# Expert-block hand-over in a mixture-of-experts layer: PSUM banks for turned rows, block-start table entry, and release of the weight staging buffers

A Trainium2 kernel in raw Bass, reviewed for correctness before it was run.

## The reference

~~~python
import math
import jax
import jax.numpy as jnp
from jax import lax
import numpy as np
D_MODEL = 1024
BATCH = 1
SEQ = 512
DEPTH = 1
DEC_BATCH = 8
DEC_SEQ = 1
PAST_LEN = 2048
PAGE_SIZE = 128
N_META = 16
GLA_HEADS = 4
GLA_DK = 64
GLA_DV = 128
GLA_LOWRANK = 16
GLA_GATE_TAU = 16.0
GLA_CHUNK = 64
SWA_HEADS = 8
SWA_KV_HEADS = 2
SWA_HEAD_DIM = 64
SWA_GROUP = SWA_HEADS // SWA_KV_HEADS
WINDOW = 128
SWA_BLOCK = 128
NUM_BUCKETS = 32
MAX_DISTANCE = 128
N_EXPERTS = 32
TOP_K = 4
D_FF = 1024
SWIGLU_ALPHA = 1.702
SWIGLU_LIMIT = 7.0
MOE_BLOCK = 128
RMS_EPS = 1e-6
GLA_QK = GLA_HEADS * GLA_DK
GLA_V = GLA_HEADS * GLA_DV
SWA_Q = SWA_HEADS * SWA_HEAD_DIM
SWA_KV = SWA_KV_HEADS * SWA_HEAD_DIM
MIX_WIDTH = GLA_V + SWA_Q
IN_SIZES = (GLA_QK, GLA_QK, GLA_V, GLA_V, GLA_LOWRANK, SWA_Q, SWA_KV, SWA_KV)
D_IN = GLA_QK * 2 + GLA_V * 2 + GLA_LOWRANK + SWA_Q + SWA_KV * 2
kernel_name = "hymba_gla_swa_sink_moe_step"
def _split_points(sizes):
    pts, acc = [], 0
    for s in sizes[:-1]:
        acc += s
        pts.append(acc)
    return pts
def rms_norm(x, g):
    xf = x.astype(jnp.float32)
    y = xf * lax.rsqrt(jnp.mean(xf * xf, axis=-1, keepdims=True) + RMS_EPS)
    return (y * g.astype(jnp.float32)).astype(x.dtype)
def t5_bucket(dist):
    n = jnp.maximum(dist, 0)
    max_exact = NUM_BUCKETS // 2
    nf = jnp.maximum(n, 1).astype(jnp.float32)
    large = max_exact + (jnp.log(nf / max_exact) / math.log(MAX_DISTANCE / max_exact)
                         * (NUM_BUCKETS - max_exact)).astype(jnp.int32)
    large = jnp.minimum(large, NUM_BUCKETS - 1)
    return jnp.where(n < max_exact, n, large)
def project_mixer_inputs(h, w_in, w_a_up, b_a):
    lead = h.shape[:-1]
    gq, gk, gv, gr, ga, sq, sk, sv = jnp.split(h @ w_in, _split_points(IN_SIZES), axis=-1)
    gq = gq.reshape(*lead, GLA_HEADS, GLA_DK) * (GLA_DK ** -0.5)
    gk = gk.reshape(*lead, GLA_HEADS, GLA_DK)
    gv = gv.reshape(*lead, GLA_HEADS, GLA_DV)
    log_a = jax.nn.log_sigmoid((ga @ w_a_up + b_a).astype(jnp.float32)) / GLA_GATE_TAU
    log_a = log_a.reshape(*lead, GLA_HEADS, GLA_DK)
    sq = sq.reshape(*lead, SWA_KV_HEADS, SWA_GROUP, SWA_HEAD_DIM)
    sk = sk.reshape(*lead, SWA_KV_HEADS, SWA_HEAD_DIM)
    sv = sv.reshape(*lead, SWA_KV_HEADS, SWA_HEAD_DIM)
    return gq, gk, gv, gr, log_a, sq, sk, sv
def gla_chunked(q, k, v, log_a, s0, chunk):
    B, L, H, dk = q.shape
    dv = v.shape[-1]
    nc = L // chunk
    def to_chunks(t):
        return t.astype(jnp.float32).reshape(B, nc, chunk, H, t.shape[-1]).transpose(1, 0, 3, 2, 4)
    qc, kc, vc = to_chunks(q), to_chunks(k), to_chunks(v)
    bc = jnp.cumsum(to_chunks(log_a), axis=-2)
    causal = jnp.tril(jnp.ones((chunk, chunk), jnp.float32))
    def step(S, inp):
        qi, ki, vi, bi = inp
        qt = qi * jnp.exp(bi)
        kt = ki * jnp.exp(-bi)
        A = jnp.einsum('bhtd,bhsd->bhts', qt, kt) * causal
        o = jnp.einsum('bhtd,bhde->bhte', qt, S) + jnp.einsum('bhts,bhse->bhte', A, vi)
        b_last = bi[..., -1:, :]
        S = jnp.exp(b_last[..., 0, :])[..., :, None] * S + jnp.einsum(
            'bhsd,bhse->bhde', ki * jnp.exp(b_last - bi), vi)
        return S, o
    S, o = lax.scan(step, s0.astype(jnp.float32), (qc, kc, vc, bc))
    o = o.transpose(1, 0, 3, 2, 4).reshape(B, L, H, dv)
    return o, S
def sink_attention(q, k, v, dist, valid, sinks, bias_table):
    s = jnp.einsum('...qhgd,...shd->...hgqs', q, k).astype(jnp.float32) * (SWA_HEAD_DIM ** -0.5)
    Qn, Kn = dist.shape
    bias = bias_table.astype(jnp.float32)[t5_bucket(dist)]
    bias = jnp.moveaxis(bias, -1, 0).reshape(SWA_KV_HEADS, SWA_GROUP, Qn, Kn)
    s = jnp.where(valid, s + bias, -jnp.inf)
    sink = sinks.astype(jnp.float32).reshape(SWA_KV_HEADS, SWA_GROUP, 1, 1)
    m = jnp.maximum(jnp.max(s, axis=-1, keepdims=True), sink)
    p = jnp.exp(s - m)
    p = p / (jnp.sum(p, axis=-1, keepdims=True) + jnp.exp(sink - m))
    return jnp.einsum('...hgqs,...shd->...qhgd', p.astype(v.dtype), v)
def swa_prompt(q, k, v, sinks, bias_table):
    B, L = q.shape[:2]
    nb = -(-L // SWA_BLOCK)
    pad = nb * SWA_BLOCK - L
    def pad_end(t):
        return jnp.pad(t, [(0, 0), (0, pad)] + [(0, 0)] * (t.ndim - 2))
    qb = pad_end(q).reshape(B, nb, SWA_BLOCK, SWA_KV_HEADS, SWA_GROUP, SWA_HEAD_DIM)
    kb = pad_end(k).reshape(B, nb, SWA_BLOCK, SWA_KV_HEADS, SWA_HEAD_DIM)
    vb = pad_end(v).reshape(B, nb, SWA_BLOCK, SWA_KV_HEADS, SWA_HEAD_DIM)
    def with_prev(t):
        prev = jnp.pad(t, [(0, 0), (1, 0), (0, 0), (0, 0), (0, 0)])[:, :-1]
        return jnp.concatenate([prev, t], axis=2)
    i = jnp.arange(SWA_BLOCK)[:, None]
    j = jnp.arange(2 * SWA_BLOCK)[None, :]
    dist = i - j + SWA_BLOCK
    blk = jnp.arange(nb)[:, None, None]
    key_exists = (blk * SWA_BLOCK - SWA_BLOCK + j[None]) >= 0
    valid = ((dist >= 0) & (dist < WINDOW))[None] & key_exists
    o = sink_attention(qb, with_prev(kb), with_prev(vb), dist, valid[:, None, None], sinks, bias_table)
    return o.reshape(B, nb * SWA_BLOCK, SWA_HEADS, SWA_HEAD_DIM)[:, :L]
def swa_sample(q, k, v, cache_k, cache_v, sinks, bias_table):
    S = q.shape[1]
    kk = jnp.concatenate([cache_k.astype(k.dtype), k], axis=1)
    vv = jnp.concatenate([cache_v.astype(v.dtype), v], axis=1)
    i = jnp.arange(S)[:, None]
    j = jnp.arange(WINDOW + S)[None, :]
    dist = i + WINDOW - j
    valid = (dist >= 0) & (dist < WINDOW)
    o = sink_attention(q, kk, vv, dist, valid, sinks, bias_table)
    return o.reshape(q.shape[0], S, SWA_HEADS, SWA_HEAD_DIM), kk[:, -WINDOW:], vv[:, -WINDOW:]
def combine_mixer_outputs(o_gla, gr, o_swa, g_gla_out, g_swa_out, w_out, dtype):
    lead = o_gla.shape[:-2]
    gate = jax.nn.silu(gr.astype(jnp.float32)).reshape(*lead, GLA_HEADS, GLA_DV)
    o_gla = (rms_norm(o_gla, g_gla_out) * gate).reshape(*lead, GLA_V)
    o_swa = rms_norm(o_swa.reshape(*lead, SWA_Q), g_swa_out)
    o = jnp.concatenate([o_gla.astype(dtype), o_swa.astype(dtype)], axis=-1)
    return o @ w_out
def mixer_prompt(h, mp, bias_table):
    w_in, w_a_up, b_a, g_gla_out, g_swa_out, sinks, w_out = mp
    gq, gk, gv, gr, log_a, sq, sk, sv = project_mixer_inputs(h, w_in, w_a_up, b_a)
    B, L = h.shape[:2]
    pad = (-L) % GLA_CHUNK
    def pad_front(t):
        return jnp.pad(t, [(0, 0), (pad, 0), (0, 0), (0, 0)])
    s0 = jnp.zeros((B, GLA_HEADS, GLA_DK, GLA_DV), jnp.float32)
    o_gla, s_new = gla_chunked(pad_front(gq), pad_front(gk), pad_front(gv), pad_front(log_a), s0, GLA_CHUNK)
    o_gla = o_gla[:, pad:]
    o_swa = swa_prompt(sq, sk, sv, sinks, bias_table)
    out = combine_mixer_outputs(o_gla, gr, o_swa, g_gla_out, g_swa_out, w_out, h.dtype)
    return out, s_new, sk[:, -WINDOW:], sv[:, -WINDOW:]
def mixer_sample(h, s0, cache_k, cache_v, mp, bias_table):
    w_in, w_a_up, b_a, g_gla_out, g_swa_out, sinks, w_out = mp
    gq, gk, gv, gr, log_a, sq, sk, sv = project_mixer_inputs(h, w_in, w_a_up, b_a)
    o_gla, s_new = gla_chunked(gq, gk, gv, log_a, s0, h.shape[1])
    o_swa, k_new, v_new = swa_sample(sq, sk, sv, cache_k, cache_v, sinks, bias_table)
    out = combine_mixer_outputs(o_gla, gr, o_swa, g_gla_out, g_swa_out, w_out, h.dtype)
    return out, s_new, k_new, v_new
def clamped_swiglu(hh):
    gate = jnp.minimum(hh[..., :D_FF], SWIGLU_LIMIT)
    lin = jnp.clip(hh[..., D_FF:], -SWIGLU_LIMIT, SWIGLU_LIMIT)
    return gate * jax.nn.sigmoid(SWIGLU_ALPHA * gate) * (lin + 1)
def moe_ffn(x2d, w_router, b_router, w_up, b_up, w_down, b_down):
    T, D = x2d.shape
    logits = (x2d @ w_router).astype(jnp.float32) + b_router.astype(jnp.float32)
    top_v, top_e = lax.top_k(logits, TOP_K)
    gates = jax.nn.softmax(top_v, axis=-1)
    n_slots = T * TOP_K
    slot_e = top_e.reshape(-1)
    slot_tok = jnp.repeat(jnp.arange(T, dtype=jnp.int32), TOP_K)
    slot_g = gates.reshape(-1)
    order = jnp.argsort(slot_e)
    e_sorted = slot_e[order]
    counts = jnp.bincount(slot_e, length=N_EXPERTS)
    padded = (counts + MOE_BLOCK - 1) // MOE_BLOCK * MOE_BLOCK
    pad_end = jnp.cumsum(padded)
    pad_start = pad_end - padded
    start = jnp.cumsum(counts) - counts
    dest = pad_start[e_sorted] + jnp.arange(n_slots) - start[e_sorted]
    n_blocks = -(-n_slots // MOE_BLOCK) + N_EXPERTS
    n_pad = n_blocks * MOE_BLOCK
    tok_of_slot = jnp.full((n_pad,), T, jnp.int32).at[dest].set(slot_tok[order])
    g_of_slot = jnp.zeros((n_pad,), jnp.float32).at[dest].set(slot_g[order])
    blk_e = jnp.minimum(jnp.searchsorted(pad_end, jnp.arange(n_blocks) * MOE_BLOCK, side='right'),
                        N_EXPERTS - 1)
    xs = jnp.concatenate([x2d, jnp.zeros((1, D), x2d.dtype)], axis=0)[tok_of_slot]
    xs = xs.reshape(n_blocks, MOE_BLOCK, D)
    def expert_block(args):
        xb, e = args
        hh = xb @ w_up[e] + b_up[e]
        return clamped_swiglu(hh) @ w_down[e] + b_down[e]
    ys = lax.map(expert_block, (xs, blk_e)).reshape(n_pad, D)
    ys = ys * g_of_slot[:, None].astype(ys.dtype)
    return jnp.zeros((T + 1, D), ys.dtype).at[tok_of_slot].add(ys)[:T]
def setup_inputs(seed: int = 0) -> dict:
    key = jax.random.key(seed)
    ks = iter(jax.random.split(key, 32))
    f32 = jnp.float32
    def nrm(shape, scale=1.0):
        return jax.random.normal(next(ks), shape, f32) * scale
    def gain(shape):
        return 1.0 + nrm(shape, 0.1)
    return {
        "x_prompt": nrm((BATCH, SEQ, D_MODEL)),
        "x_sample": nrm((DEC_BATCH, DEC_SEQ, D_MODEL)),
        "state_gla": nrm((DEPTH, DEC_BATCH, GLA_HEADS, GLA_DK, GLA_DV)),
        "cache_swa_k": nrm((DEPTH, DEC_BATCH, WINDOW, SWA_KV_HEADS, SWA_HEAD_DIM)),
        "cache_swa_v": nrm((DEPTH, DEC_BATCH, WINDOW, SWA_KV_HEADS, SWA_HEAD_DIM)),
        "meta_tokens": nrm((N_META, D_MODEL)),
        "rel_bias_table": nrm((NUM_BUCKETS, SWA_HEADS), 0.5),
        "g_mix": gain((DEPTH, D_MODEL)),
        "w_in": nrm((DEPTH, D_MODEL, D_IN), D_MODEL ** -0.5),
        "w_a_up": nrm((DEPTH, GLA_LOWRANK, GLA_QK), GLA_LOWRANK ** -0.5),
        "b_a": nrm((DEPTH, GLA_QK), 0.1),
        "g_gla_out": gain((DEPTH, GLA_DV)),
        "g_swa_out": gain((DEPTH, SWA_Q)),
        "attn_sinks": nrm((DEPTH, SWA_HEADS), 0.5),
        "w_out": nrm((DEPTH, MIX_WIDTH, D_MODEL), MIX_WIDTH ** -0.5),
        "g_ffn": gain((DEPTH, D_MODEL)),
        "w_router": nrm((DEPTH, D_MODEL, N_EXPERTS), D_MODEL ** -0.5),
        "b_router": nrm((DEPTH, N_EXPERTS), 0.01),
        "w_up": nrm((DEPTH, N_EXPERTS, D_MODEL, 2 * D_FF), D_MODEL ** -0.5),
        "b_up": nrm((DEPTH, N_EXPERTS, 2 * D_FF), 0.01),
        "w_down": nrm((DEPTH, N_EXPERTS, D_FF, D_MODEL), D_FF ** -0.5),
        "b_down": nrm((DEPTH, N_EXPERTS, D_MODEL), 0.01),
        "g_final": gain((D_MODEL,)),
    }
def reference(x_prompt, x_sample, state_gla, cache_swa_k, cache_swa_v, meta_tokens, rel_bias_table,
              g_mix, w_in, w_a_up, b_a, g_gla_out, g_swa_out, attn_sinks, w_out,
              g_ffn, w_router, b_router, w_up, b_up, w_down, b_down, g_final):
    B = x_prompt.shape[0]
    meta = jnp.broadcast_to(meta_tokens.astype(x_prompt.dtype)[None], (B, N_META, D_MODEL))
    xp = jnp.concatenate([meta, x_prompt], axis=1)
    xs = x_sample
    sp_list, kp_list, vp_list, ss_list, ks_list, vs_list = [], [], [], [], [], []
    for l in range(DEPTH):
        mp = (w_in[l], w_a_up[l], b_a[l], g_gla_out[l], g_swa_out[l], attn_sinks[l], w_out[l])
        mix_p, s_p, k_p, v_p = mixer_prompt(rms_norm(xp, g_mix[l]), mp, rel_bias_table)
        mix_s, s_s, k_s, v_s = mixer_sample(rms_norm(xs, g_mix[l]), state_gla[l], cache_swa_k[l],
                                            cache_swa_v[l], mp, rel_bias_table)
        xp = xp + mix_p
        xs = xs + mix_s
        if l == DEPTH - 1:
            xp = xp[:, N_META:]
        hp = rms_norm(xp, g_ffn[l])
        hs = rms_norm(xs, g_ffn[l])
        xp = xp + moe_ffn(hp.reshape(-1, D_MODEL), w_router[l], b_router[l], w_up[l], b_up[l],
                          w_down[l], b_down[l]).reshape(xp.shape)
        xs = xs + moe_ffn(hs.reshape(-1, D_MODEL), w_router[l], b_router[l], w_up[l], b_up[l],
                          w_down[l], b_down[l]).reshape(xs.shape)
        sp_list.append(s_p)
        kp_list.append(k_p)
        vp_list.append(v_p)
        ss_list.append(s_s)
        ks_list.append(k_s)
        vs_list.append(v_s)
    y_prompt = rms_norm(xp, g_final)
    y_sample = rms_norm(xs, g_final)
    new_state_gla_prompt = jnp.stack(sp_list)
    new_cache_swa_k_prompt = jnp.stack(kp_list)
    new_cache_swa_v_prompt = jnp.stack(vp_list)
    new_state_gla_sample = jnp.stack(ss_list)
    new_cache_swa_k_sample = jnp.stack(ks_list)
    new_cache_swa_v_sample = jnp.stack(vs_list)
    return (y_prompt, y_sample, new_state_gla_prompt, new_cache_swa_k_prompt, new_cache_swa_v_prompt,
            new_state_gla_sample, new_cache_swa_k_sample, new_cache_swa_v_sample)
_drawn_inputs = setup_inputs
def setup_inputs(seed=0):
    import zlib
    import numpy as np
    out = dict(_drawn_inputs(seed))
    spreads = {}
    factors = {'attn_sinks': 8.0, 'b_up': 8.0, 'b_down': 8.0}
    for name, (base, spread) in spreads.items():
        noise = np.random.default_rng([zlib.crc32(name.encode()), seed]).standard_normal(out[name].shape)
        drawn = base * np.exp(spread * noise) if base else spread * noise
        out[name] = jnp.asarray(drawn.astype(out[name].dtype))
    for name, factor in factors.items():
        out[name] = (out[name] * factor).astype(out[name].dtype)
    return out
~~~

## The kernel before

This version failed with a data race:

~~~text
PsumBankConflict: PSUM bank conflict (core 0): PE WRITE(ps) and the earlier Activation READ(ps) both use PSUM bank 5, partitions 0-31, and nothing orders them: the earlier instruction is Activation instruction #194 and engine PE is only synchronized with Activation instructions through #192. Two engines may not access one 2048-byte PSUM bank within the same 32-partition quadrant at the same time, reads included and whether or not their bytes overlap (here partitions 0-63 on Activation and 0-127 on PE): the bank is one single-ported RAM per partition and the hardware does not arbitrate. On trn2 the NEFF runs to completion and NRT reports TRAINIUM_NC_ERROR_TYPE_PSUM_COLLISION (NRT_EXEC_COMPLETED_WITH_ERR, code 1004), a colliding read can return corrupted data and a colliding Activation or DVE write is mostly dropped; measured for every pairing of a PE write, an Activation read or write and a DVE read or write in one block, clean across quadrants and across banks. Order the two with a semaphore wait, or put them on different banks. (neuron-cc's scheduler fences such pairs, in a pass concourse does not run; Tile serializes the accesses to each PSUM bank.)
Prior Instruction I-1582 : ACT Activation out=[dt.float32@xT_75_set+33024:[[512, 64], [1, 256]]] in=[dt.float32@ps_set+2624:[[4096, 64], [128, 4], [1, 64]], 0, 1, 0] func=ActivationFunctionType.Copy  update:S[xT_ready]+=4
[cut]
~~~

Parts that the change does not touch are left out, as marked.

~~~python
import math
from contextlib import ExitStack
import concourse.bass as bass
from concourse import mybir
F32 = mybir.dt.float32
F32R = mybir.dt.float32r
BF16 = mybir.dt.bfloat16
I32 = mybir.dt.int32
U32 = mybir.dt.uint32
ALU = mybir.AluOpType
ACT = mybir.ActivationFunctionType
AX = mybir.AxisListType.X
P = 128
D = 1024
KT = D // P
SEQ, META, NS = 512, 16, 8
SMALL = META + NS
PT = SEQ // P
NTILE = PT + 1
T = SMALL + SEQ
HALF = T // 2
TOK = SEQ + NS
GH, DK, DV, LOWRANK, CHUNK = 4, 64, 128, 16, 64
QH, KVH, HD, WIN = 8, 2, 64, 128
NE, TOPK, FF = 32, 4, 1024
ALPHA, LIMIT, EPS, TAU = 1.702, 7.0, 1e-6, 16.0
BUCKETS = 32
GQ, GK, GV = 0, GH * DK, 2 * GH * DK
GR = GV + GH * DV
GA = GR + GH * DV
SQ = GA + LOWRANK
SK = SQ + QH * HD
SV = SK + KVH * HD
DIN = SV + KVH * HD
MASKED = -1e30
SUB = 64
MAXBLK = NE + TOK * TOPK // SUB + 1
EARLY_TILES = PT
BLKS = MAXBLK + 3
EXTRA = (TOK - 1) // SUB
FAR = 65536.0
ROUND = 12582912.0
UNIT = 2048
COLS = D // 2 // 32
UPU, DNU = 8, 4
UPB = UPU + DNU
BY_LANDING = [3, 2, 0, 1, 4, 5, 6, 7]
STAGED = (UPU - 2, UPU - 1)
HF = D // 2
SQRT_HD = HD ** -0.5
NVEC = 2 * KT + 2
ROWS = 4
def moe_layer(nc, x_prompt, x_sample, state_gla, cache_k, cache_v, meta, bias_tab, g_mix, w_in, w_a_up, b_a,
              g_gla, g_swa, sinks, w_out, g_ffn, w_router, b_router, w_up, b_up, w_down, b_down, g_final,
              bucket_hot, y_p, y_s, st_p, ck_p, cv_p, st_s, ck_s, cv_s):
    xn_dram = nc.dram_tensor("expert_inputs", (TOK, D), F32, kind="Internal").ap()
    slot_dram = nc.dram_tensor("slot_outputs", (TOK * TOPK, D), F32, kind="Internal").ap()
    xn_halves = xn_dram.rearrange("t (h x) -> (t h) x", h=2)
    slot_halves = slot_dram.rearrange("s (h x) -> (s h) x", h=2)
    skew_dram = nc.dram_tensor("bias_rows", (P, QH * 3 * P), F32, kind="Internal").ap()
    rows = [SMALL] + [P] * PT
    cols = [(0, SMALL)] + [(SMALL + P * i, SMALL + P * (i + 1)) for i in range(PT)]
    with ExitStack() as ctx:
        def sem(name):
            return ctx.enter_context(nc.semaphore(name))
        base = (nc.sbuf_base + 31) // 32 * 32
        room = (nc.sbuf_usable_end - base) // 32 * 32
        ctx.enter_context(nc.sbuf_tensor("arena", [P, (room - 64) // 4], F32))
# ... lines 69 to 82 left out
        END = room - 64
        LOW = [RAW0 + UNIT * 4 * i for i in range(UPB)]
        HIGH = [HIGH0 + UNIT * 4 * i for i in range(6)]
        UP_AT = [HIGH[0], HIGH[1], LOW[10], LOW[11], LOW[0], LOW[1], LOW[2], LOW[3]]
        UP_STAGE_AT = [LOW[5], LOW[6]]
        DOWN_AT = [LOW[4], LOW[9], HIGH[2], HIGH[3]]
        DOWN_STAGE_AT = [LOW[7], LOW[8], HIGH[4], HIGH[5]]
        SLOTS_AT = UP_STAGE_AT + UP_AT[0:6]
# ... lines 91 to 122 left out
        R = Region(SPL0, HIGH0)
# ... lines 124 to 135 left out
        R = Region(DOWN_AT[0], DOWN_AT[0] + UNIT * 4)
# ... lines 137 to 139 left out
        R = Region(DOWN_AT[2], DOWN_AT[2] + 2 * UNIT * 4)
# ... lines 141 to 144 left out
        R = Region(LATE0, HIGH1)
# ... lines 146 to 151 left out
        SLOT_ORDER = [(1, 0), (1, 1), (2, 0), (2, 1), (4, 0), (3, 0), (3, 1), (4, 1)]
        ON_TENSOR = {2: (3,), 4: (2, 3)}
        SEEDED = (0, 3)
        LAST_ORDER = (0, 3, 1, 2, 4)
        def slot_pair(t, i):
            return unit(SLOTS_AT[SLOT_ORDER.index((t, i))]).rearrange("p (k n) -> p k n", k=2)
        R = Region(RAW0, SPL0)
# ... lines 159 to 165 left out
        R = Region(SPL0, KEEP0)
# ... lines 167 to 177 left out
        B = Region(gla0 + 3 * 2 * T * 4, R.at)
        skew_src = B("skew_src", [P, QH, 3 * P])
        ks_rows = R("ks_rows", [P, NTILE, 2, P])
        B = Region(R.at, R.at + NTILE * KVH * HD * 4)
# ... lines 182 to 184 left out
        B = Region(R.at, HIGH1)
# ... lines 186 to 227 left out
        B = Region(SPL0, SPL0 + KT * T * 4)
# ... lines 229 to 233 left out
        B = Region(gla0, gla0 + 3 * 2 * T * 4)
# ... lines 235 to 238 left out
        B = Region(RAW0, w_ab_end)
        w_out_sb = B("w_out_sb", [P, KT, D])
        xr = B("xr", [P, D])
        B = Region(w_c0, x_at)
# ... lines 243 to 252 left out
        B = Region(x_at + D * 4, SPL0)
# ... lines 254 to 266 left out
        B = Region(tables_at, SPL0 + KT * T * 4)
# ... lines 268 to 277 left out
        blocks_ahead = B("blocks_ahead", [NE, NE])
        blk_cols = B("blk_cols", [P, 8])
        early_pos = B("early_pos", [P, EARLY_TILES])
        early_pad = B("early_pad", [P, 1])
# ... lines 282 to 286 left out
        ps = ctx.enter_context(nc.psum_tensor("ps", [P, 8, 512], F32))
# ... lines 288 to 323 left out
        landed = [sem(f"landed{j}") for j in range(UPB)]
        rows_asked = weights_asked = sem("asked")
        up_used, dn_used = sem("up_used"), sem("dn_used")
        hit_ready, list_psum, idx_ready, gathered = sem("hit_ready"), sem("list_psum"), sem("idx_ready"), sem("gathered")
        dests_made, lists_psum, lists_ready = sem("dests_made"), sem("lists_psum"), sem("lists_ready")
# ... lines 329 to 334 left out
        y_ready, scattered = sem("y_ready"), sem("scattered")
        up_moved, FLANKS, down_moved, SCAN_SET = flanks, 2, scan_set, 3
        t_loaded, t_diags, t_pairs = [sem(f"t_loaded{t}") for t in range(NTILE)], sem("t_diags"), sem("t_pairs")
        t_rest_loaded, T_REST = ld_x, 32
# ... lines 339 to 345 left out
        COLP = ([("ga", w_a_cols, 0), ("sk", w_a_cols, SK - GA), ("z0", None, 0), ("z1", None, P)]
                + [(f"sq{j}", w_a_cols, SQ - GA + j * P) for j in range(4)]
                + [("gk0", w_b_cols, GK), ("gk1", w_b_cols, GK + P), ("gq0", w_b_cols, GQ), ("gq1", w_b_cols, GQ + P)])
        NCOLP = 2 * len(COLP)
        NZ = 8
        NROWP = 2 + 3 * PT
        QUAD = [slice(32 * i, 32 * i + SMALL) for i in range(4)]
        LOADED_SAMPLE, LOADED_SMALL = 5 * 16, 7 * 16
# ... lines 354 to 367 left out
        NCONST = 17 + 2 * NTILE
# ... lines 369 to 372 left out
            return ps[0:r, pair_bank(t):pair_bank(t) + 2, :].rearrange("p a n -> p (a n)")
        COUNTS_AT = ROWS * BLKS
        NB_ROW = blk_row[0:1, COUNTS_AT:COUNTS_AT + 1]
        def block_count(e):
            return e.value_load(NB_ROW, min_val=NE + 1, max_val=MAXBLK)
        def scattered_blocks(e):
            return e.value_load(blk_row[0:1, COUNTS_AT + 1:COUNTS_AT + 2], min_val=NE, max_val=MAXBLK - 1)
        def sent_blocks(e):
            return e.value_load(blk_row[0:1, COUNTS_AT + 2:COUNTS_AT + 3], min_val=NE - 1, max_val=MAXBLK - 2)
        def entry(row, b):
            at = slice(BLKS * row + b, BLKS * row + b + 1) if isinstance(b, int) else bass.ds(b + BLKS * row, 1)
            return blk_row[0:1, at]
        def expert(e, b):
            if isinstance(b, int) and b == 0:
                return 0
            return e.value_load(entry(0, b), min_val=0, max_val=NE - 1)
        def is_new(e, b):
            return e.value_load(entry(1, b), min_val=0, max_val=3)
        def own_start(e, b):
            return e.value_load(entry(2, b), min_val=1, max_val=MAXBLK - 1)
        def previous_start(e, b):
            return e.value_load(entry(3, b), min_val=1, max_val=MAXBLK - 1)
        def column(b):
            return slice(b, b + 1) if isinstance(b, int) else bass.ds(b, 1)
        FIRST_BANKS, TURN_BANKS = (3, 2), ((0, 1), (7, 5), (7, 5))
        POS_BANK, ORDER_BANK, TABLE_AT = 4, 6, 2 * NE
        TABLE_COLS = (0, 1, 4, 5, 2)
        THIRD_BANKS = (3, 4)
        TURN_ORDER = ((0, 1), (0, 1), (0, 1))
        def list_at(b):
            return ps[:, 5, 0:4] if b else ps[:, 0, 8:12]
        def turned(b, a, h):
            return ps[0:SUB, TURN_BANKS[b][a], :].rearrange("p (c h s) -> p h c s", c=4, h=2)[:, h]
        block = ctx.enter_context(nc.Block())
        @block.gpsimd
        def _(pool):
            own = Own(pool, pool_own)
            made = Own(pool, consts)
            pool.memset(ident[:], 0.0).then_inc(pool_own, 1)
            pool.memset(same_chunk[:], 1.0).then_inc(pool_own, 1)
            pool.memset(before[:], 1.0).then_inc(pool_own, 1)
            pool.memset(row_ok[:], 1.0).then_inc(pool_own, 1)
            own.n = 4
# ... lines 416 to 470 left out
            last_out = pool.to_reg(2 * TOK * TOPK - 1)
            def gather(b, o=None):
                idx = row_idx_fourth if isinstance(b, int) and b == 3 else row_idx
                if o is None:
                    pool.wait_ge(idx_ready, b + 1)
                if isinstance(b, int) and b in (1, 2, 3):
                    pool.wait_ge(x0_psum, 2 * b)
                elif not (isinstance(b, int) and b == 0):
                    pool.wait_ge(x_held, b - 1)
                if o is not None:
                    o.do(pool.tensor_copy(row_idx[:], row_idx_all[:, column(b)]))
                pool.sem_inc(rows_asked, 1)
                pool.indirect_dma_start(x_rows[:], None, xn_halves,
                                        bass.IndirectOffsetOnAxis(ap=idx[:, 0:1], axis=0),
                                        bounds_check=last_row, oob_is_err=False).then_inc(gathered, 16)
            def scatter(b, o):
# ... lines 487 to 489 left out
                pool.indirect_dma_start(slot_halves, bass.IndirectOffsetOnAxis(ap=out_idx[:, 0:1], axis=0),
                                        y_rows[:], None, bounds_check=last_out,
                                        oob_is_err=False).then_inc(scattered, 16)
            gather(0)
# ... lines 494 to 498 left out
            pool.wait_ge(lists_ready, 1)
            nb = block_count(pool)
            pool.wait_ge(slots_cleared, CLEARED)
            scatter(0, own)
            before_loop = own.n
            last = scattered_blocks(pool)
            with pool.Fori(2, last) as b:
                COPIES = 2
# ... lines 507 to 518 left out
        def _(sp):
            def up_source(e, j, n):
                return w_up[0, column(e)].rearrange("a (p c) n -> p a c n", c=UPU)[:, 0, j:j + n]
            def down_source(e, j):
                return w_down[0, column(e)].rearrange("a (p c r) n -> c p (a r n)", c=DNU, r=2)[j]
            def load_first(j):
                sp.dma_start(unit(UP_AT[j]), up_source(0, j, 1)).then_inc(landed[j], 16)
            def load_first_down(j):
                sp.dma_start(unit(DOWN_AT[j]), down_source(0, j)).then_inc(landed[UPU + j], 16)
            def load_second(j):
                sp.dma_start(unit(UP_STAGE_AT[j - STAGED[0]]), up_source(1, j, 1)).then_inc(second_landed, 16)
            def load_second_down(j):
                sp.dma_start(unit(DOWN_STAGE_AT[j]), down_source(1, j)).then_inc(second_landed, 16)
            def load_up_pair(e, j, cond):
                at = UP_STAGE_AT[0] if j in STAGED else UP_AT[j]
                sp.sem_inc(weights_asked, 1)
                sp.dma_start(unit(at, 2), up_source(e, j, 2), cond=cond).then_inc(landed[j], 16)
            def load_down(e, j, cond):
                sp.sem_inc(weights_asked, 1)
                sp.dma_start(unit(DOWN_STAGE_AT[j]), down_source(e, j), cond=cond).then_inc(landed[UPU + j], 16)
            for j in range(UPB):
# ... lines 540 to 593 left out
            for t in range(NTILE):
                n, lo = (NS, META) if t == 0 else (P, 0)
                first = SEQ if t == 0 else P * (t - 1)
                if t == PT:
# ... lines 598 to 607 left out
                    load_first_down(3)
                    load_second(STAGED[0])
                    sp.wait_ge(mixT_psum, 2 * NTILE)
                    load_second(STAGED[1])
                    sp.wait_ge(out_psum, NTILE)
                    for j in range(4, UPU):
                        load_first(j)
                sp.wait_ge(h2_ready, t + 1)
                if t == PT:
                    sp.wait_ge(slots_cleared, CLEARED)
                sp.dma_start(xn_dram[first:first + n, :], h2[lo:lo + n, :]).then_inc(h2_stored, 16)
                if t < PT:
                    sp.dma_start(xr[:], x_prompt[0, P * t:P * t + P, :]).then_inc(ld_xr, 16)
            load_first_down(0)
            sp.wait_ge(part_psum, NTILE)
            sp.wait_ge(h2_stored, 16 * NTILE)
            sp.wait_ge(caches_stored, 2 * 16)
            load_second_down(0)
            load_second_down(1)
            def load_ups(b):
                e_up, new = expert(sp, b), is_new(sp, b)
                start, previous = own_start(sp, b), previous_start(sp, b)
                sp.wait_ge(landed[STAGED[0]], 16 * b)
                sp.wait_ge(up_moved, 2 * previous + 2)
                load_up_pair(e_up, STAGED[0], new // 2)
                for j in range(0, STAGED[0], 2):
                    sp.wait_ge(landed[j], 16 * b)
                    sp.wait_ge(up_used, UPU * start + (j + 2 - UPU))
                    load_up_pair(e_up, j, new % 2)
            def load_downs(b):
                e_dn, new, previous = expert(sp, b), is_new(sp, b), previous_start(sp, b)
                for j in range(DNU):
                    sp.wait_ge(landed[UPU + j], 16 * b)
                    sp.wait_ge(down_moved, DNU * previous + (j + 1))
                    load_down(e_dn, j, new // 2)
            sp.wait_ge(table_made, 1)
            nb = block_count(sp)
            sp.wait_ge(second_landed, SECOND_LANDED + 4 * 16)
            load_ups(2)
            sp.wait_ge(lists_ready, 1)
            load_second_down(2)
            load_second_down(3)
            load_ups(3)
            sp.wait_ge(second_landed, SECOND_LANDED + 6 * 16)
            load_downs(2)
            with sp.Fori(4, nb) as b:
                load_ups(b)
                load_downs(b - 1)
            def load_small():
                for i in range(2):
                    sp.dma_start(t_small[SUB * i:SUB * i + NS * TOPK, :],
                                 slot_dram[TOPK * SEQ:TOPK * (SEQ + NS), HF * i:HF * i + HF]).then_inc(t_loaded[0], 16)
            def load_last_down(e, j):
                sp.wait_ge(down_moved, DNU * last_start + (j + 1))
                sp.dma_start(unit(DOWN_STAGE_AT[j]), down_source(e, j)).then_inc(last_down_landed[j], 16)
            def load_slots(n):
                t, i = SLOT_ORDER[n]
                token = P * (t - 1)
                slots = slot_dram[TOPK * token:TOPK * (token + P), :].rearrange("(p k) n -> p k n", k=TOPK)
                if n < 2:
                    sp.wait_ge(up_moved, 2 * sent + 4)
                else:
                    sp.wait_ge(up_used, UPU * sent + (UPU + n - 1))
                sp.dma_start(slot_pair(t, i), slots[:, 2 * i:2 * i + 2, :]).then_inc((t_loaded[t], t_rest_loaded[t])[i], 16)
            sent = sent_blocks(sp)
            e_dn, last_start = expert(sp, nb - 1), own_start(sp, nb - 2)
            for j in range(DNU):
                load_last_down(e_dn, j)
            sp.wait_ge(scattered, 16 * sent)
            for n in range(len(SLOT_ORDER)):
                load_slots(n)
            sp.wait_ge(dn_used, DNU * sent + 3 * DNU)
            load_small()
            sp.dma_start(g_final_bc[:], g_final.rearrange("(a n) -> a n", a=1).to_broadcast([P, D])).then_inc(ld_gfinal, 16)
            parts = [(NS, META, SEQ)] + [(P, 0, P * i) for i in range(PT)]
            for i, t in enumerate(LAST_ORDER):
                n, first_row, token = parts[t]
                dst = y_s.rearrange("b s d -> (b s) d") if t == 0 else y_p[0, token:token + n, :]
                sp.wait_ge(t_y, i + 1)
                sp.dma_start(dst, t_x2[t][first_row:first_row + n, :]).then_inc(t_stored, 16)
            sp.wait_ge(t_stored, 16 * NTILE)
        @block.scalar
        def _(act):
            own = Own(act, act_own)
# ... lines 692 to 855 left out
            for t in range(NTILE):
# ... lines 857 to 863 left out
                if t == PT:
                    act.wait_ge(banks_written, 2)
                    seed_up(0, FIRST_BANKS)
                    take_turned(0, xT_first)
                if 0 < t < PT:
# ... lines 869 to 880 left out
                    swa_root(PT)
                gate_powers(t)
            act.drain().then_inc(mixer_left, 1)
            def seed_down(b):
                act.wait_ge(down_staged, b + 1)
                act.wait_ge(y_ready, b + 1)
                act.activation(ps[:, 2, :], bias_dn[:], ACT.Copy).then_inc(down_seeded, 1)
            def hold(b):
                act.wait_ge(gathered, 16 * b + 16)
                act.wait_ge(xT_ready, 16 * b)
                act.activation(x_hold[:], x_rows[:], ACT.Copy).then_inc(x_held, 1)
            def sigmoid(b):
                act.wait_ge(g_ready, b + 1)
                act.activation(act_s[:], act_g[:], ACT.Sigmoid, scale=ALPHA).then_inc(sigm_ready, 1)
            def y_out(b):
                act.wait_ge(dn_used, DNU * b + 3 * DNU)
                act.wait_ge(y_free, b + 1)
                act.activation(y_rows[:], ps[:, 2, :], ACT.Copy).then_inc(y_ready, 1)
            act.sem_inc(y_ready, 1)
            act.wait_ge(banks_written, 3)
            seed_up(1, (0, 1))
            take_turned(1, xT)
            sigmoid(0)
            act.wait_ge(up_read, 1)
            seed_down(0)
            act.wait_ge(banks_written, 4)
            seed_up(2, THIRD_BANKS)
            act.wait_ge(up_used, UPU)
            take_turned(2, xT_first)
            sigmoid(1)
            y_out(0)
            seed_down(1)
            act.sem_inc(x_held, 2)
            hold(3)
            def move_ups(b):
                new = is_new(act, b) % 2
                act.wait_ge(landed[STAGED[0]], 16 * b + 16)
                for i, j in enumerate(STAGED):
                    act.wait_ge(up_used, UPU * b + (j + 1 - UPU))
                    act.activation(unit(UP_AT[j]).unsqueeze(1), staged_or_home(UP_STAGE_AT[i], UP_AT[j], new),
                                   ACT.Copy).then_inc(up_moved, 1)
            def move_downs(b):
                new = is_new(act, b) % 2
                for j in range(DNU):
                    act.wait_ge(landed[UPU + j], 16 * b + 16)
                    act.wait_ge(dn_used, DNU * b + (DNU + j + 1))
                    act.activation(unit(DOWN_AT[j]).unsqueeze(1), staged_or_home(DOWN_STAGE_AT[j], DOWN_AT[j], new),
                                   ACT.Copy).then_inc(down_moved, 1)
            act.wait_ge(table_made, 1)
            nb = block_count(act)
            act.sem_inc(up_moved, 2 * len(STAGED) - FLANKS)
            act.sem_inc(down_moved, 2 * DNU - SCAN_SET)
            act.wait_ge(up_read, 2)
            seed_up(3, (0, 1))
            move_ups(2)
            y_out(1)
            move_downs(2)
            sigmoid(2)
            act.wait_ge(up_read, 3)
            seed_down(2)
            move_ups(3)
            hold(4)
            last = scattered_blocks(act)
            with act.Fori(3, last) as b:
                sigmoid(b)
                act.wait_ge(up_read, b + 1)
                seed_up(b + 1, (0, 1))
                move_ups(b + 1)
                hold(b + 2)
                y_out(b - 1)
# ... lines 951 to 958 left out
            seed_down(last)
            nb = block_count(act)
            act.wait_ge(y_ready, nb)
            for n in range(2):
                act.activation(y_pair[0:SUB, n, :], y_rows[SUB * n:SUB * n + SUB, :], ACT.Copy).then_inc(hitT_copied, 1)
# ... lines 964 to 970 left out
            for t in ON_TENSOR:
                for k in ON_TENSOR[t]:
                    act.activation(t_diag[:, t, k - 2, :], ident[:], ACT.Copy, scale=gates[:, t, k:k + 1]).then_inc(t_diags, 1)
            act.wait_ge(dn_used, DNU * nb + 2 * DNU)
            for n in range(2):
                act.activation(y_pair[SUB:P, n, :], ps[SUB * n:SUB * n + SUB, 2, :], ACT.Copy).then_inc(hitT_copied, 1)
# ... lines 977 to 988 left out
        def _(dve):
# ... lines 990 to 1068 left out
            for b in range(NS):
                step(dve.tensor_scalar(k_diag[:, b, :], k_rows_s[:].rearrange("p r x -> p (r x)"),
                                       ident[0:SMALL, META + b:META + b + 1], None, ALU.mult))
            settle()
            for r in range(2):
# ... lines 1074 to 1106 left out
            do(dve.tensor_tensor(p_s[:], ps[0:QH, 2:4, :].rearrange("p a (b j) -> p (a b) j", b=4),
                                 bc(bias_s[:], 1, [QH, NS, WIN]), ALU.add))
            do(dve.tensor_reduce(small_s[:, 0, :], p_s[:], AX, ALU.max))
            do(dve.tensor_scalar(small_s[:, 0, :], small_s[:, 0, :], sink_col[:], None, ALU.max))
            step(dve.tensor_scalar(small_s[:, 1, :], small_s[:, 0, :], -1.0, sink_col[:], ALU.mult, ALU.add))
            step(dve.tensor_tensor(p_s[:], p_s[:], bc(small_s[:, 0, :], 2, [QH, NS, WIN]), ALU.subtract))
# ... lines 1113 to 1242 left out
            def choose(t):
                r = rows[t]
                dve.wait_ge(lg_psum, t + 1)
                lg = ps[0:r, 7, 256:256 + NE]
                do(dve.max(top_v[0:r, :], lg))
                step(dve.max_index(top_i[0:r, :], top_v[0:r, :], lg))
                step(dve.tensor_scalar(norm[0:r, 40:41], top_v[0:r, 0:1], -1.0, None, ALU.mult))
                settle()
                dve.sem_inc(top_ready, 1)
            def route_experts(t):
# ... lines 1253 to 1259 left out
                if t == 0:
                    do(dve.tensor_scalar(of, of, row_ok[:], None, ALU.mult))
                with nc.allow_low_precision(reason="zeros and ones"):
                    do(dve.tensor_reduce(m_keep[0:r, t, :], of.rearrange("p k e -> p e k"), AX, ALU.add))
                dve.sem_inc(routed, 1)
            def route_gates(t):
                r = rows[t]
                dve.wait_ge(gate_exp, t + 1)
                do(dve.reciprocal(norm[0:r, 42:43], norm[0:r, 41:42]))
                step(dve.tensor_scalar(gates[0:r, t, :], norm[0:r, 32:36], norm[0:r, 42:43], None, ALU.mult))
                settle()
            def pick_columns(o, e_up, e_dn):
                o.step(dve.tensor_copy(up_cols[:].unsqueeze(1), bias_cols[:, column(e_up), 0:2 * COLS]))
                o.step(dve.tensor_copy(down_cols[:].unsqueeze(1), bias_cols[:, column(e_dn), 2 * COLS:3 * COLS]))
                o.settle()
            def stage_up():
# ... lines 1276 to 1283 left out
            def indices(b):
# ... lines 1285 to 1287 left out
                do(dve.tensor_reduce(found[:], list_at(b), AX, ALU.add))
                dve.tensor_scalar((row_idx_fourth if b == 3 else row_idx)[:], found[:], far_half[:], None,
                                  ALU.add).then_inc(idx_ready, 1)
            def early_list():
# ... lines 1292 to 1297 left out
                compare(early_pos[:].unsqueeze(2), EARLY_TILES)
                do(dve.tensor_scalar(early_pad[:], early_pad[:], float(SUB), None, ALU.add))
            def stage_first():
                dve.wait_ge(outputs, 4 * 16)
# ... lines 1302 to 1362 left out
            def find_rows(b):
                e = expert(dve, b)
                do(dve.tensor_scalar(shifted[:].unsqueeze(2), pos_table[:, :, column(e)], blk_start[:, column(b)], None, ALU.subtract))
                dve.wait_ge(list_psum, b)
                compare(shifted[:].unsqueeze(2))
# ... lines 1368 to 1404 left out
            step(dve.tensor_copy(counts[:, 1:NE], count[:, 1:NE]))
            step(dve.tensor_scalar(counts[:, 0:1], count[:, 0:1], early_pad[:], float(SUB + 1), ALU.add, ALU.max))
            step(dve.memset(one_hot[:, 0, :], 1.0))
            settle()
            indices(1)
            for m in range(EXTRA):
                step(dve.tensor_scalar(over[:, m, :], counts[:], float(SUB * (m + 1)), None, ALU.is_gt))
            settle()
            many = over[:, 0, :]
            step(dve.tensor_reduce(blk_count[:], over[:].rearrange("p m e -> p e m"), AX, ALU.add))
            do(dve.tensor_tensor_scan(rank_many[:], one_hot[:, 0, :], many, 0.0, ALU.mult, ALU.add))
            all_many = rank_many[:, NE - 1:NE]
            step(dve.tensor_scalar(blk_count[:], blk_count[:], 1.0, None, ALU.add))
            step(dve.tensor_scalar(weight[:, 0:1], all_many, -1.0, NE + 1.0, ALU.mult, ALU.add))
            step(dve.tensor_scalar(weight[:, 1:2], all_many, 1.0, None, ALU.add))
            do(dve.tensor_scalar(key_many[:], rank_many[:], 2.0, -1.0, ALU.mult, ALU.add))
            do(dve.scalar_tensor_tensor(key[:], slots_row[:, 0:NE], 2.0, key_many[:], ALU.mult, ALU.subtract))
            step(dve.tensor_scalar(key_many[:], key_many[:], weight[:, 0:1], 0.5, ALU.mult, ALU.add))
            do(dve.tensor_scalar(key[:], key[:], weight[:, 1:2], None, ALU.mult))
            do(dve.tensor_tensor(key_many[:], key_many[:], key[:], ALU.subtract))
            do(dve.tensor_tensor(key_many[:], key_many[:], many, ALU.mult))
# ... lines 1426 to 1432 left out
            do(dve.tensor_reduce(own_cols[:], own_pair[:], AX, ALU.add))
            do(dve.tensor_scalar(blocks_ahead[:], key[0:NE, :], own_cols[:, 0:1], own_cols[:, 1:2], ALU.is_gt, ALU.mult))
            dve.sem_inc(order_made, 1)
            step(dve.tensor_reduce(blk_cols[:, 3:4], blk_count[:], AX, ALU.add))
            dve.wait_ge(order_psum, 1)
            start = ps[:, ORDER_BANK, 0:NE]
            step(dve.tensor_tensor(blk_end[:], blk_count[:], start, ALU.add))
            step(dve.tensor_scalar(one_hot[:, 1, :], start, pidx[:], None, ALU.is_equal))
            step(dve.tensor_scalar(one_hot[:, 3, :], start, pidx[:], None, ALU.is_le))
            settle()
            step(dve.tensor_reduce(blk_cols[:, 6:7], one_hot[:, 3, :], AX, ALU.add))
            do(dve.scalar_tensor_tensor(over[:, 0, :], blk_end[:], pidx[:], one_hot[:, 3, :], ALU.is_gt, ALU.mult))
            step(dve.tensor_tensor(one_hot[:, 0, :], over[:, 0, :], slots_row[:, 0:NE], ALU.mult))
            step(dve.tensor_tensor(one_hot[:, 2, :], start, over[:, 0, :], ALU.mult))
            step(dve.tensor_scalar(blk_cols[:, 7:8], blk_cols[:, 6:7], 2.0, 2.0, ALU.not_equal, ALU.mult))
            settle()
            do(dve.tensor_reduce(blk_cols[:, 0:3], one_hot[:, 0:3, :], AX, ALU.add))
            step(dve.scalar_tensor_tensor(one_hot[:, 3, :], blk_end[:], blk_cols[:, 2:3], start, ALU.is_equal, ALU.mult))
            step(dve.tensor_scalar(blk_cols[:, 4:5], blk_cols[:, 2:3], 1.0, None, ALU.max))
            step(dve.scalar_tensor_tensor(blk_cols[:, 1:2], blk_cols[:, 7:8], 1.0, blk_cols[:, 1:2], ALU.add, ALU.mult))
            settle()
            step(dve.tensor_reduce(blk_cols[:, 5:6], one_hot[:, 3, :], AX, ALU.add))
            do(dve.tensor_scalar(blk_cols[:, 2:3], blk_cols[:, 2:3], pidx[:], -float(SUB), ALU.subtract, ALU.mult))
            do(dve.tensor_scalar(blk_cols[:, 5:6], blk_cols[:, 5:6], 1.0, None, ALU.max))
            for i, c in enumerate(TABLE_COLS):
                step(dve.tensor_scalar(blk_diag[:, i, :], ident[0:BLKS, 0:BLKS], blk_cols[0:BLKS, c:c + 1], None, ALU.mult))
            settle()
            dve.sem_inc(over_made, 1)
            dve.wait_ge(over_psum, 1)
            step(dve.tensor_copy(blk_start[:], ps[:, ORDER_BANK, TABLE_AT + ROWS * BLKS:TABLE_AT + (ROWS + 1) * BLKS]))
            step(dve.tensor_copy(blk_row[0:1, 0:ROWS * BLKS], ps[0:1, ORDER_BANK, TABLE_AT:TABLE_AT + ROWS * BLKS]))
            for i in range(3):
                step(dve.tensor_scalar(blk_row[0:1, COUNTS_AT + i:COUNTS_AT + i + 1], blk_cols[0:1, 3:4], -float(i), None, ALU.add))
            settle()
            dve.sem_inc(table_made, 1)
            dve.sem_inc(mixer_left, 1)
            find_rows(2)
            dve.wait_ge(mixer_left, 4)
            dve.wait_ge(slots_cleared, CLEARED)
            def clamp(b, banks=(0, 1)):
                dve.wait_ge(up_used, UPU * b + UPU)
                dve.tensor_scalar(act_g[:], ps[:, banks[0], :], LIMIT, None, ALU.min).then_inc(g_ready, 1)
                dve.tensor_scalar(act_l[:], ps[:, banks[1], :], LIMIT, -LIMIT, ALU.min, ALU.max).then_inc(up_read, 1)
            def swiglu(o, b):
                dve.wait_ge(up_read, b + 1)
# ... lines 1478 to 1487 left out
            def turn_x(b, part):
                early = 6
                first, last = ((0, early), (early, UPU))[part]
                dve.wait_ge(x_held, b)
                dve.wait_ge(up_used, UPU * b + (last - UPU))
                turn(lambda p, group: xT[p, first:last, 32 * group:32 * group + 32],
                     lambda p, parity: x_hold[p].rearrange("p (q r c) -> p q c r", q=2, c=UPU)[:, parity, first:last], xT_ready)
            def turn_fourth():
                dve.wait_ge(x_held, 3)
                dve.wait_ge(up_used, 2 * UPU)
                turn(lambda p, group: xT[p, :, 32 * group:32 * group + 32],
                     lambda p, parity: x_hold[p].rearrange("p (q r c) -> p q c r", q=2, c=UPU)[:, parity], xT_ready)
                dve.sem_inc(xT_ready, 8)
            def turn_a(b, dst):
                dve.wait_ge(a_ready, b + 1)
                turn(lambda p, group: dst[p, :, :, 32 * group:32 * group + 32],
                     lambda p, parity: act_g[p].rearrange("p (q r c t) -> p q c t r", q=2, c=DNU, t=2)[:, parity], aT_ready)
            def stage(o, b):
                dve.wait_ge(up_staged, b + 1)
                dve.wait_ge(down_staged, b)
                pick_columns(o, expert(dve, b + 1), expert(dve, b))
                dve.wait_ge(up_seeded, b + 1)
                stage_up().then_inc(up_staged, 1)
                dve.wait_ge(down_seeded, b)
                stage_down().then_inc(down_staged, 1)
            def gate_hits(o, b, side):
                e = expert(dve, b)
                o.step(dve.tensor_scalar(t_shift[:].unsqueeze(2), pos_table[:, :, column(e)], blk_start[:, column(b)], None,
                                         ALU.subtract))
                o.step(dve.tensor_tensor(t_rank[:].unsqueeze(3), chosen[:, :, :, column(e)], gates[:].unsqueeze(3), ALU.mult))
# ... lines 1518 to 1521 left out
                dve.tensor_tensor(t_hit[:, :, side], t_hit[:, :, side], bc(t_gate[:], 2, [P, NTILE, SUB]),
                                  ALU.mult).then_inc(hits_made, 1)
            clamp(0, FIRST_BANKS)
            indices(2)
            find_rows(3)
            dve.wait_ge(up_staged, 2)
            dve.wait_ge(down_staged, 2)
            pick_columns(own, expert(dve, 2), 0)
            dve.wait_ge(up_seeded, 2)
            stage_up().then_inc(up_staged, 1)
# ... lines 1532 to 1549 left out
            with dve.Fori(3, last) as b:
                STEPS = 3
                o = Own(dve, dve_own, b * STEPS + (before_loop - 3 * STEPS))
                dve.wait_ge(dn_used, DNU * b + DNU)
                turn_a(b - 1, aT)
                stage(o, b)
# ... lines 1556 to 1561 left out
            last = scattered_blocks(dve)
            nb = block_count(dve)
            own = Own(dve, dve_own, last * STEPS + (before_loop - 3 * STEPS))
            dve.wait_ge(dn_used, DNU * last + DNU)
            turn_a(last - 1, aT)
            stage(own, last)
# ... lines 1568 to 1570 left out
            dve.wait_ge(hits_made, 4)
            gate_hits(own, nb - 1, 1)
            dve.tensor_tensor(small_hit[0:SMALL].rearrange("p (c s k) -> p c s k", s=NS, k=TOPK),
                              ident[0:SMALL, META:SMALL].unsqueeze(1).unsqueeze(3).to_broadcast([SMALL, 4, NS, TOPK]),
# ... lines 1575 to 1579 left out
            swiglu(own, last)
            turn_a(nb - 1, aT_last)
            def last_norm(t):
                r = rows[t]
# ... lines 1584 to 1588 left out
            def weigh_slots(t):
                r = rows[t]
                x2 = t_x2[t]
                dve.wait_ge(t_loaded[t], 16)
                for k in range(TOPK - len(ON_TENSOR.get(t, ()))):
                    if k == 0 and t in SEEDED:
                        dve.wait_ge(t_pairs, 1)
# ... lines 1596 to 1619 left out
        def _(pe):
# ... lines 1621 to 1955 left out
            def up_products(j, rows_in, banks):
                w = unit(UP_AT[j])
                for bank in range(2):
                    for i in range(2):
                        c = FF * bank + HF * i
                        ins = mm(ps[SUB * i:SUB * i + SUB, banks[bank], :], rows_in[:, j, :], w[:, c:c + HF], start=False,
                                 stop=(j == UPU - 1), skip_group_check=True)
                ins.then_inc(up_used, 1)
            def first_half(n, half):
                j = BY_LANDING[n]
# ... lines 1966 to 1976 left out
                if half == 1:
                    ins.then_inc(up_used, 1)
            def first_up(n):
                first_half(n, 0)
# ... lines 1981 to 2033 left out
            def up_landed(j, b):
                if j in STAGED:
                    pe.wait_ge(up_moved, 2 * b + (j - STAGED[0] + 1))
                elif j % 2 == 0:
                    pe.wait_ge(landed[j], 16 * b + 16)
# ... lines 2039 to 2079 left out
            def down(b):
                pe.wait_ge(down_seeded, b + 1)
                pe.wait_ge(aT_ready, 8 * b + 8)
                for j in range(DNU):
                    pe.wait_ge(down_moved, DNU * b + (j + 1))
                    down_products(j, aT, unit(DOWN_AT[j]))
            def last_down(b):
# ... lines 2087 to 2153 left out
_INS = ["x_prompt", "x_sample", "state_gla", "cache_swa_k", "cache_swa_v", "meta_tokens", "rel_bias_table", "g_mix",
        "w_in", "w_a_up", "b_a", "g_gla_out", "g_swa_out", "attn_sinks", "w_out", "g_ffn", "w_router", "b_router",
        "w_up", "b_up", "w_down", "b_down", "g_final"]
_OUTS = [(1, SEQ, D), (NS, 1, D), (1, 1, GH, DK, DV), (1, 1, WIN, KVH, HD), (1, 1, WIN, KVH, HD), (1, NS, GH, DK, DV),
# ... lines 2158 to 2163 left out
def kernel(**inputs):
# ... lines 2165 to 2170 left out
    for name in _INS:
        a = _np.ascontiguousarray(inputs[name])
        arrays[f"in_{name}_dram"] = a
        args.append(nc.dram_tensor(f"in_{name}_dram", a.shape, _mybir.dt.from_np(a.dtype), kind="ExternalInput").ap())
# ... lines 2175 to 2178 left out
    args.append(nc.dram_tensor("in_bucket_dram", hot.shape, F32, kind="ExternalInput").ap())
    for i, shape in enumerate(_OUTS):
        args.append(nc.dram_tensor(f"out_{i}_dram", shape, F32, kind="ExternalOutput").ap())
# ... lines 2182 to 2185 left out
~~~

## The change

The change removes a PSUM bank conflict between the row-list matmul in bank 5 and ScalarE's copies of block 1's turned rows. It puts chunks 0–3 in bank 5 and chunks 4–7 in bank 7, so the wait PE already makes for the first four chunks also frees bank 5. The table row that held an expert's first block now holds the block before it, which simplifies the wait expressions. The credits for blocks 0 and 1 on `up_moved` and `down_moved` are given as soon as the mixer ends, and extra `weights_asked` increments separate consecutive SP waits, so weight prefetch can start earlier.

~~~diff
--- before.py
+++ after.py
@@ -387,15 +387,15 @@
                 return 0
             return e.value_load(entry(0, b), min_val=0, max_val=NE - 1)
         def is_new(e, b):
             return e.value_load(entry(1, b), min_val=0, max_val=3)
-        def own_start(e, b):
-            return e.value_load(entry(2, b), min_val=1, max_val=MAXBLK - 1)
+        def block_ahead(e, b):
+            return e.value_load(entry(2, b), min_val=0, max_val=MAXBLK - 1)
         def previous_start(e, b):
             return e.value_load(entry(3, b), min_val=1, max_val=MAXBLK - 1)
         def column(b):
             return slice(b, b + 1) if isinstance(b, int) else bass.ds(b, 1)
-        FIRST_BANKS, TURN_BANKS = (3, 2), ((0, 1), (7, 5), (7, 5))
+        FIRST_BANKS, TURN_BANKS = (3, 2), ((0, 1), (5, 7), (5, 7))
         POS_BANK, ORDER_BANK, TABLE_AT = 4, 6, 2 * NE
         TABLE_COLS = (0, 1, 4, 5, 2)
         THIRD_BANKS = (3, 4)
         TURN_ORDER = ((0, 1), (0, 1), (0, 1))
@@ -625,20 +625,23 @@
             load_second_down(0)
             load_second_down(1)
             def load_ups(b):
                 e_up, new = expert(sp, b), is_new(sp, b)
-                start, previous = own_start(sp, b), previous_start(sp, b)
+                ahead, previous = block_ahead(sp, b), previous_start(sp, b)
                 sp.wait_ge(landed[STAGED[0]], 16 * b)
+                sp.sem_inc(weights_asked, 1)
                 sp.wait_ge(up_moved, 2 * previous + 2)
                 load_up_pair(e_up, STAGED[0], new // 2)
                 for j in range(0, STAGED[0], 2):
                     sp.wait_ge(landed[j], 16 * b)
-                    sp.wait_ge(up_used, UPU * start + (j + 2 - UPU))
+                    sp.sem_inc(weights_asked, 1)
+                    sp.wait_ge(up_used, UPU * ahead + (j + 2))
                     load_up_pair(e_up, j, new % 2)
             def load_downs(b):
                 e_dn, new, previous = expert(sp, b), is_new(sp, b), previous_start(sp, b)
                 for j in range(DNU):
                     sp.wait_ge(landed[UPU + j], 16 * b)
+                    sp.sem_inc(weights_asked, 1)
                     sp.wait_ge(down_moved, DNU * previous + (j + 1))
                     load_down(e_dn, j, new // 2)
             sp.wait_ge(table_made, 1)
             nb = block_count(sp)
@@ -657,9 +660,9 @@
                 for i in range(2):
                     sp.dma_start(t_small[SUB * i:SUB * i + NS * TOPK, :],
                                  slot_dram[TOPK * SEQ:TOPK * (SEQ + NS), HF * i:HF * i + HF]).then_inc(t_loaded[0], 16)
             def load_last_down(e, j):
-                sp.wait_ge(down_moved, DNU * last_start + (j + 1))
+                sp.wait_ge(down_moved, DNU * ahead + (DNU + j + 1))
                 sp.dma_start(unit(DOWN_STAGE_AT[j]), down_source(e, j)).then_inc(last_down_landed[j], 16)
             def load_slots(n):
                 t, i = SLOT_ORDER[n]
                 token = P * (t - 1)
@@ -669,9 +672,9 @@
                 else:
                     sp.wait_ge(up_used, UPU * sent + (UPU + n - 1))
                 sp.dma_start(slot_pair(t, i), slots[:, 2 * i:2 * i + 2, :]).then_inc((t_loaded[t], t_rest_loaded[t])[i], 16)
             sent = sent_blocks(sp)
-            e_dn, last_start = expert(sp, nb - 1), own_start(sp, nb - 2)
+            e_dn, ahead = expert(sp, nb - 1), block_ahead(sp, nb - 2)
             for j in range(DNU):
                 load_last_down(e_dn, j)
             sp.wait_ge(scattered, 16 * sent)
             for n in range(len(SLOT_ORDER)):
@@ -895,8 +898,10 @@
             def y_out(b):
                 act.wait_ge(dn_used, DNU * b + 3 * DNU)
                 act.wait_ge(y_free, b + 1)
                 act.activation(y_rows[:], ps[:, 2, :], ACT.Copy).then_inc(y_ready, 1)
+            act.sem_inc(up_moved, 2 * len(STAGED) - FLANKS)
+            act.sem_inc(down_moved, 2 * DNU - SCAN_SET)
             act.sem_inc(y_ready, 1)
             act.wait_ge(banks_written, 3)
             seed_up(1, (0, 1))
             take_turned(1, xT)
@@ -927,10 +932,8 @@
                     act.activation(unit(DOWN_AT[j]).unsqueeze(1), staged_or_home(DOWN_STAGE_AT[j], DOWN_AT[j], new),
                                    ACT.Copy).then_inc(down_moved, 1)
             act.wait_ge(table_made, 1)
             nb = block_count(act)
-            act.sem_inc(up_moved, 2 * len(STAGED) - FLANKS)
-            act.sem_inc(down_moved, 2 * DNU - SCAN_SET)
             act.wait_ge(up_read, 2)
             seed_up(3, (0, 1))
             move_ups(2)
             y_out(1)
@@ -1447,9 +1450,9 @@
             step(dve.tensor_scalar(blk_cols[:, 7:8], blk_cols[:, 6:7], 2.0, 2.0, ALU.not_equal, ALU.mult))
             settle()
             do(dve.tensor_reduce(blk_cols[:, 0:3], one_hot[:, 0:3, :], AX, ALU.add))
             step(dve.scalar_tensor_tensor(one_hot[:, 3, :], blk_end[:], blk_cols[:, 2:3], start, ALU.is_equal, ALU.mult))
-            step(dve.tensor_scalar(blk_cols[:, 4:5], blk_cols[:, 2:3], 1.0, None, ALU.max))
+            step(dve.tensor_scalar(blk_cols[:, 4:5], blk_cols[:, 2:3], -1.0, 0.0, ALU.add, ALU.max))
             step(dve.scalar_tensor_tensor(blk_cols[:, 1:2], blk_cols[:, 7:8], 1.0, blk_cols[:, 1:2], ALU.add, ALU.mult))
             settle()
             step(dve.tensor_reduce(blk_cols[:, 5:6], one_hot[:, 3, :], AX, ALU.add))
             do(dve.tensor_scalar(blk_cols[:, 2:3], blk_cols[:, 2:3], pidx[:], -float(SUB), ALU.subtract, ALU.mult))
~~~

## The check

The check is the build for the chip, then a run in the instruction-level simulator with its race detector on. The run must end, and the outputs must be finite and agree with the reference within bounds. The ways it can end:

A. it passes
B. a data race: two accesses to the same memory (SBUF, PSUM or DRAM) that nothing orders, a PSUM bank conflict among them
C. a semaphore race: a wait that different increments can meet, or an increment or clear that is not ordered with a wait and can change what the wait sees
D. deadlock or hang: instructions wait on each other for ever, whether the build finds the cycle, the simulator stops, or the run times out
E. NaN or inf turns up in an output or on the way
F. wrong values: finite, but they differ from the reference by more than the check allows
G. a read of memory that was never written or still holds another tile's data, or an access out of bounds
H. the build refuses the kernel: no space, an operand or instruction that the hardware rules do not allow, or a check of the builder such as low-precision accumulation
I. the chip stops the program with an error

## The review, before the run

**PSUM banks 5 and 7.** The reported ACT read starts at element 2624, which is bank 5 (2560) plus 64, so h=1. Its output offset 33024 is 64·512+256, which is partition 64, chunks 4–7. It is therefore the a=1, h=1 copy of `take_turned(1, xT)`, the last of four that each add 4 to `xT_ready`. PE was ordered through #192, which fits the a=0, h=1 copy. The 128-partition PE write fits `list_at(b)` = `ps[:, 5, 0:4]`.

With `(5, 7)`, both bank 5 reads are the a=0 copies, and PE has already waited for those. The late a=1 reads move to bank 7. The visible earlier user of bank 7 is the logits at `ps[0:r, 7, 256:256+NE]`. `choose` reads them before the full counts, list 1 or gather(1) exist, so they are finished.

Turn 1 after list 1 and turn 2 after list 2 are ordered through `indices` → `idx_ready` → gather → `gathered`. Turn 2 against turn 1 keeps the same a-to-a pairing, because both entries were swapped.

The doubtful place is list 3. It also uses bank 5, and `row_idx_fourth` suggests that its indices are made early. If PE writes list 3 before turn 2, then turn 2 now reaches bank 5 one step sooner, and `indices(3)` must already be ordered before it. If list 3 sits inside up(2) after chunk 3, the swap helps it exactly as it helps list 2. The PE code is not shown. A write of the full lists to bank 7 is a similar unknown.

**Table entry.** The old row was max(start,1) and the new one is max(start−1,0).
- `UPU*start+(j+2-UPU)` equals `UPU*ahead+(j+2)` for start ≥ 1. For start 0 both give j+2.
- `load_last_down` is equal too, because block nb−2 is far beyond expert 0.
- `blk_cols[:, 4:5]` is still computed before column 2 is overwritten. The new `min_val=0` admits the zero.

**Early credits.** The semaphores are reused: `flanks` ends at 2 and `scan_set` at 3. Adding 2 and 5 gives 4 and 8, which is two blocks' worth. By this point ACT has run `gate_powers` for all tiles. From the names, the earlier waits on both semaphores belong to the mixer and so come first. After that only ACT increments them.

- `load_ups(2)` needs 2·1+2=4 and now passes at once. Block 2 can at most start the second expert, whose `is_new` is 1. So `new // 2` is 0 and the staged buffers are not overwritten.
- A third expert at block 3 has previous=2. It needs `up_moved` ≥ 6, which means `move_ups(2)` has finished, and `down_moved` from 9 upward.
- The unstaged pairs used to wait, through ACT's `sigmoid(1)`, until all of up(1) was done. They now depend on `up_used` ≥ 8+j+2 alone. That is enough if up(1) runs its chunks in natural order, which the a=0/a=1 split suggests.
- `load_second_down(2)` and `(3)` lose the edge through `hold(3)`, which covered `indices(3)`. The explicit `sp.wait_ge(lists_ready, 1)` remains and appears meant to guard that region.
- PE's down(1) still waits on `down_seeded`. `seed_down(1)` follows `take_turned(2)` and `y_out(0)`, so bank 2 and the turned banks stay ordered.

**`weights_asked`.** Increments rise from 8 to 16 per block, about 1,000 over at most 65 blocks, which is the scale of `landed` and `gathered`. No visible code waits on this semaphore.

**Deadlock.** SP only loses blocking, and no new wait cycle appears.

**Numerics and shapes.** Unchanged: the values are the same, both banks have the same shape, and no new tile is read before it is written.

**Least trust.** The swap for block 2, against list 3 and any other use of bank 7. Next comes the lost ACT→SP edge before `load_second_down(2)`.

Chances: A 61%, B 23%, C 6%, D 3%, E 1%, F 3%, G 1%, H 2%, I 0%.

Forecast: A.

## The result

The version passed the check. It also gave the right result on a Trainium2 chip.

## Why

**Bank 5.** The race message decides this place. PE was ordered behind Activation only through #192, while #194 still read bank 5. The read's start, 2624, is bank 5 (5·512 = 2560) plus 64, so it is the h=1 copy. Its destination, 33024 = 64·512 + 256, is partition 64, chunks 4–7. That is the a=1 half of the rows taken by `take_turned(1, xT)`.

The old entry `(7, 5)` gave a=1 bank 5. The new entry `(5, 7)` gives bank 5 to a=0. With `TURN_ORDER` at `(0, 1)`, and if the four copies follow one another, a=0 ends at #192. The wait PE already had then covers both of block 1's turned-row reads of bank 5, and this pair needs no new wait.

Both entries were swapped. If only block 1's entry had changed, block 2's first half would have gone to bank 7, where block 1's later half is read last. That variant was not run.

**Table row.** The stored value went from max(start, 1) to max(start − 1, 0), and each use was rewritten to match.
- `sp.wait_ge(up_used, UPU * ahead + (j + 2))`: for start ≥ 1 this equals the old 8·start + j − 6. For start 0 both give j + 2.
- `sp.wait_ge(down_moved, DNU * ahead + (DNU + j + 1))`: for start ≥ 1 both give 4·start + j + 1. For start 0 both give 5 + j.

Had the last line kept `DNU * last_start + (j + 1)` with the new value, the wait would have been four counts low and could have let a load into `DOWN_STAGE_AT` too early. Zero is now a legal entry, and `block_ahead` declares `min_val=0`. Column 4 is still computed from column 2 before column 2 is rewritten.

**Early credits.** With `FLANKS` 2 and `SCAN_SET` 3, the moved lines bring `up_moved` to 4 and `down_moved` to 8, two blocks' worth. `load_ups(2)` needs 2·1 + 2 = 4, so its wait on `up_moved` no longer holds SP until Activation has passed `table_made`.

What keeps the staged weights whole is the condition on the load. `counts[:, 0:1]` has a floor of `float(SUB + 1)`, which is above 64, so expert 0 has at least two blocks. Block 2 therefore continues expert 0 or starts the second expert. For the second expert `blk_cols[:, 7:8]` is 0, so `is_new` is 1, and `new // 2` is 0: nothing is loaded over the staged data.

A third expert starting at block 3 has previous start 2. It needs `up_moved` ≥ 6, which only `move_ups(2)` supplies.

For an expert starting at block 2, the unstaged pairs need `up_used` ≥ 8 + j + 2. The old credit also placed them behind `sigmoid(1)`, and so behind the whole of block 1's up products. The race detector reported nothing in the run, but the printed lines do not show whether its routing starts an expert at block 2.

**`asked` increments.** `load_ups` gains four and `load_downs` four, so 8 per block become 16. No printed line waits on this semaphore.

**Not settled.** No run shows the bank swap alone, the credits alone or the table alone. The earlier failure shows only that two accesses to bank 5 were not ordered; by its message a semaphore wait or another bank would each mend that. The printed lines do not show PE's place for the third list, the earlier waits on `flanks` and `scan_set`, or why the change puts an increment between consecutive SP waits. The pass shows that the detector found nothing unordered in the run, not which line orders those places.

## On a chip

The chip run gave the right result for its inputs, but the loads depend on routing (`cond=new // 2`, `cond=new % 2`, the block count), and other routings were not run; this rests on the code. The Trainium skill, in "PSUM — Partial Sum Buffer", says that the chip does not arbitrate a bank collision and that reads near the edge of an overlap can be wrong without an error, so the simulator's check of order carries weight beyond one good chip run.

## The review in hindsight

The forecast was right. The deciding step was reading the message's offsets: "bank 5 (2560) plus 64, so h=1", partition 64, chunks 4–7, and then "PE was ordered through #192, which fits the a=0, h=1 copy". That showed that the swap moves exactly the unordered reads out of bank 5. The staged-weight argument through `is_new` also reached the right conclusion.

Two points were right but could have been argued more closely. The review says the `load_last_down` wait is equal "because block nb−2 is far beyond expert 0". No such condition is needed, since start 0 gives 5 + j in both versions. It also states "Block 2 can at most start the second expert" without a line; the floor `float(SUB + 1)` on `counts[:, 0:1]` gives expert 0 its two blocks and would have closed that point.

The doubts about list 3 and bank 7 concerned PE lines that are not printed, and they were marked as such. The pass answers them for this run, without showing which lines do the ordering.

## What to carry to other kernels

When a race message names the last instruction an engine is ordered behind, decode its offsets and ask which buffer would already be free at that point; exchanging two banks may then mend that pair without a new wait, but every other access to both banks has to be checked as well. When a stored index changes meaning, work out every wait that uses it at the clamped end as well as in the general case, and check the declared load bounds. When credits are given earlier, list what the old place ordered by accident and find for each item the wait or load condition that still protects it.
